# A change to a kernel

A Trainium2 kernel in Tile for eight cores. Each change is traced through the code before it is run; then its result is given, and at the end why.

## The inputs

From the reference program:

~~~python
D_MODEL = 1024
BATCH = 1
SEQ = 512
DEPTH = 2
HEAD_DIM = 64
ROT_DIM = HEAD_DIM // 4
ROPE_THETA = 500000.0
A_Q_HEADS = 8
A_KV_HEADS = 2
A_WINDOW = 128
B_GROUPS = ((128, 1), (512, 4), (2048, 16))
N_B_GROUPS = 3
B_HEADS_PER_GROUP = 4
D_FF = 4 * D_MODEL
PLE_DIM = 256
N_BRANCHES = 2
LN_EPS = 1e-5
DEEPNORM_ALPHA = (2 * DEPTH) ** 0.25
DEEPNORM_BETA = (8 * DEPTH) ** -0.25
A_Q_W = A_Q_HEADS * HEAD_DIM
A_KV_W = A_KV_HEADS * HEAD_DIM
B_HEADS = N_B_GROUPS * B_HEADS_PER_GROUP
B_W = B_HEADS * HEAD_DIM
B_OUT_W = B_HEADS_PER_GROUP * HEAD_DIM
GATE_W = N_BRANCHES * D_MODEL
D_IN = A_Q_W + 2 * A_KV_W + 3 * B_W + GATE_W
IN_SPLITS = (A_Q_W, A_Q_W + A_KV_W, A_Q_W + 2 * A_KV_W,
             A_Q_W + 2 * A_KV_W + B_W, A_Q_W + 2 * A_KV_W + 2 * B_W,
             A_Q_W + 2 * A_KV_W + 3 * B_W)
kernel_name = "hybrid_gated_window_dilated_encoder"
~~~

The reference program's inputs, by name, type and shape, before any split over the cores:

~~~text
x: bfloat16 [1, 512, 1024]
p: bfloat16 [2, 1, 512, 256]
w_in: bfloat16 [2, 1024, 5120]
b_gate: bfloat16 [2, 2048]
a_sink: bfloat16 [2, 8]
w_branch_a: bfloat16 [2, 512, 1024]
w_branch_b: bfloat16 [2, 256, 1024]
w_out: bfloat16 [2, 1024, 1024]
ln1_g: bfloat16 [2, 1024]
ln1_b: bfloat16 [2, 1024]
w_up: bfloat16 [2, 1024, 4096]
w_down: bfloat16 [2, 4096, 1024]
w_ple_gate: bfloat16 [2, 1024, 1024]
b_ple_gate: bfloat16 [2, 1024]
w_ple: bfloat16 [2, 256, 1024]
ln2_g: bfloat16 [2, 1024]
ln2_b: bfloat16 [2, 1024]
~~~

## The kernel

This version passes the check below.

~~~python
import numpy as np
import ml_dtypes
from concourse import mybir
import contextlib
import concourse.bass as bass
BF = mybir.dt.bfloat16
HF = mybir.dt.float16
F32 = mybir.dt.float32
I32 = mybir.dt.int32
AF = mybir.ActivationFunctionType
OP = mybir.AluOpType
AX = ("core_a", "core_b", "hbm")
G = [list(range(8))]
D, SEQ, HD = 1024, 512, 64
ALPHA = float((2 * 2) ** 0.25)
EPS = 1e-5
NEG = -1e30
CH = 256
NC = SEQ // CH
def input_shard_spec():
    return {
        "w_branch_a": (None, None, AX),
        "w_branch_b": (None, None, AX),
        "w_out": (None, None, AX),
        "w_up": (None, None, AX),
        "w_down": (None, AX, None),
        "w_ple_gate": (None, None, AX),
        "w_ple": (None, None, AX),
    }
def _bf(a):
    return np.ascontiguousarray(a).astype(ml_dtypes.bfloat16)
def _tables():
    pos = np.arange(SEQ, dtype=np.float32)
    inv = np.float32(500000.0) ** (-np.arange(0, 16, 2, dtype=np.float32) / np.float32(16))
    ang = pos[:, None] * inv[None, :]
    cos, sin = np.cos(ang), np.sin(ang)
    c = np.ones((HD, SEQ), np.float32)
    s = np.zeros((HD, SEQ), np.float32)
    c[0:8], c[8:16] = cos.T, cos.T
    s[0:8], s[8:16] = sin.T, sin.T
    c, s = np.concatenate([c, c]), np.concatenate([s, s])
    rope = np.stack([c, s], axis=1)
    ropep = np.stack([rope[:, :, p::2] for p in range(2)])
    rm = np.zeros((128, 128), np.float32)
    for h in (0, 64):
        for d in range(8):
            rm[h + d + 8, h + d] = -1.0
            rm[h + d, h + d + 8] = 1.0
    ident = np.eye(128, dtype=np.float32)
    i, j = np.arange(128)[:, None], np.arange(128)[None, :]
    ma = np.zeros((128, 3, 128), np.float32)
    ma[:, 0][j < i] = NEG
    ma[:, 2][j > i] = NEG
    mb = np.zeros((2, 128, 2, 768), np.float32)
    n = np.arange(512)[None, :]
    for p in range(2):
        for e in range(2):
            row = p + 2 * e + 4 * i
            mb[p, :, e, 0:512][np.abs(row - n) > 64] = NEG
            mb[p, :, e, 512:640][np.abs(i - j) > 64] = NEG
            mb[p, :, e, 640:768][(i - j) % 4 != 0] = NEG
    return rope, ropep, rm, ident, ma, mb
def kernel(tc, ins, outs):
    nc = tc.nc
    rope, ropep, rm, ident_np, ma, mb = _tables()
    psp = nc.sync.partition_id()
    pdv = nc.vector.partition_id()
    pgp = nc.gpsimd.partition_id()
    ppe = nc.tensor.partition_id()
    par_gp = pgp % 2
    par_dv = pdv % 2
    par_pe = ppe % 2
    E = mybir.EngineType
    es = contextlib.ExitStack()
    es2 = contextlib.ExitStack()
    with es:
        K1 = es.enter_context(tc.sbuf_pool(name="const", bufs=1))
        WP = es.enter_context(tc.sbuf_pool(name="wts", bufs=1))
        XB = es.enter_context(tc.sbuf_pool(name="xb", bufs=1))
        TP = es.enter_context(tc.sbuf_pool(name="tmp", bufs=2))
        PM = es.enter_context(tc.psum_pool(name="pm", bufs=3))
        PU = es.enter_context(tc.psum_pool(name="pu", bufs=3))
        PT = es.enter_context(tc.psum_pool(name="pt", bufs=2))
        def mm_ps(shape=(128, 512), dt=F32):
            return PM.tile(list(shape), dt, name="mm", tag="mm")
        def u_ps(shape=(128, 512), dt=F32):
            return PU.tile(list(shape), dt, name="up", tag="up")
        def t_ps(shape, dt=HF):
            return PT.tile(list(shape), dt, name="tr", tag="tr")
        cnt = [0]
        def evict(out, in_):
            cnt[0] += 1
            if cnt[0] % 2:
                nc.scalar.activation(out, in_, AF.Copy)
            else:
                nc.vector.tensor_copy(out, in_)
        PACE = {"n": 0, "q": []}
        def hold(load, ref):
            tc.add_manual_dep(load.ins, ref.ins.name, mybir.DependencyInfo(mybir.DependencyClass.Sync, mybir.DependencyReason.DATA),
                              reason="keeps the DMA queue short for the exchanges")
        def ld(out, in_):
            x = nc.sync.dma_start(out=out, in_=in_)
            if PACE["n"] and len(PACE["q"]) >= PACE["n"]:
                hold(x, PACE["q"][-PACE["n"]])
            PACE["q"].append(x)
            return x
        def const(arr, name, dt=HF, eng=None):
            t = K1.tile(list(arr.shape), dt, name=name)
            a = _bf(arr) if dt == BF else arr.astype(np.float16)
            (eng or nc.sync).dma_start(out=t[:], in_=nc.inline_tensor(a, name="c_" + name)[:])
            return t
        es.enter_context(tc.manual_schedule(engines={E.PE, E.DVE, E.Activation, E.Pool, E.SP}))
        xnat = [XB.tile([128, 2, D], BF, name=f"dn{c}") for c in range(2)]
        for t in range(4):
            ld(out=xnat[t // 2][:, t % 2, :], in_=ins["x"][0, t * 128:(t + 1) * 128, :])
            if t == 0:
                identb = const(ident_np, "identb", BF)
        W = [dict() for _ in range(2)]
        def wtile(l, name, shape):
            W[l][name] = WP.tile(list(shape), BF, name=name)
            return W[l][name]
        def load_qkv(l):
            wq = wtile(l, "wq", [128, 8, 768])
            src = ins["w_in"][l].rearrange("(k p) n -> p k n", p=128)
            q0, k0, v0 = 768, 768 + 768, 768 + 1536
            h64 = (psp // 2) * 64
            kv64 = (psp // 4) * 64
            cols = [512 + kv64, k0 + h64, psp * 64, q0 + h64, 640 + kv64, v0 + h64,
                    k0 + 256 + h64, k0 + 512 + h64, q0 + 256 + h64, q0 + 512 + h64,
                    v0 + 256 + h64, v0 + 512 + h64]
            for i, c in enumerate(cols):
                ld(out=wq[:, :, i * 64:(i + 1) * 64], in_=src[:, :, bass.ds(c, 64)])
        def load_gates(l):
            wg = wtile(l, "wg", [128, 8, 256])
            src = ins["w_in"][l].rearrange("(k p) n -> p k n", p=128)
            for i in range(2):
                ld(out=wg[:, :, i * 128:(i + 1) * 128], in_=src[:, :, bass.ds(3072 + 1024 * i + psp * 128, 128)])
        def load_ple(l):
            wpl = wtile(l, "wpl", [128, 2, 128])
            ld(out=wpl[:], in_=ins["w_ple"][l].rearrange("(k p) n -> p k n", p=128))
            pn = wtile(l, "pn", [128, 4, 256])
            ld(out=pn[:], in_=ins["p"][l, 0].rearrange("(t p) n -> p t n", p=128))
        def load_mix(l):
            wa = wtile(l, "wa", [64, 8, 128])
            ld(out=wa[:], in_=ins["w_branch_a"][l].rearrange("(r p) n -> p r n", p=64))
            wb = wtile(l, "wb", [128, 4, 128])
            ld(out=wb[64:128], in_=ins["w_branch_b"][l].rearrange("(r p) n -> p r n", p=64))
            wo = wtile(l, "wo", [128, 8, 128])
            ld(out=wo[:], in_=ins["w_out"][l].rearrange("(k p) n -> p k n", p=128))
        def load_up(l):
            wu = wtile(l, "wu", [128, 8, 512])
            s = ins["w_up"][l].rearrange("(k p) n -> p k n", p=128)
            for k in range(0, 8, 2):
                ld(out=wu[:, k:k + 2, :], in_=s[:, k:k + 2, :])
            wg = wtile(l, "wpg", [128, 8, 128])
            ld(out=wg[:], in_=ins["w_ple_gate"][l].rearrange("(k p) n -> p k n", p=128))
        def load_down(l):
            wd = wtile(l, "wd", [128, 4, D])
            s = ins["w_down"][l].rearrange("(k p) n -> p k n", p=128)
            for k in range(4):
                ld(out=wd[:, k, :], in_=s[:, k, :])
        load_qkv(0)
        rmt = const(rm, "rmt", eng=nc.gpsimd)
        ropet = const(rope, "ropet", eng=nc.gpsimd)
        ropept = K1.tile([128, 2, 256], HF, name="ropept")
        nc.gpsimd.dma_start(out=ropept[:], in_=nc.inline_tensor(ropep.astype(np.float16), name="c_ropep")[bass.ds(par_gp, 1)].squeeze(0))
        ident = const(ident_np, "ident", eng=nc.gpsimd)
        mat = const(ma, "mat", BF, eng=nc.gpsimd)
        sink = K1.tile([128, 2], BF, name="sink")
        nc.gpsimd.dma_start(out=sink[:], in_=ins["a_sink"][:, bass.ds(pgp, 1)].rearrange("l o -> o l").partition_broadcast(128).squeeze(1))
        pv = K1.tile([128, 128], BF, name="pv")
        nc.gpsimd.memset(pv[:], 0.0)
        PCI = {}
        r = 0
        for nm in ("ln1_g", "ln1_b", "ln2_g", "ln2_b", "b_ple_gate", "b_gate"):
            n = 32 if nm == "b_gate" else 16
            nc.gpsimd.dma_start(out=pv[r:r + n, :], in_=ins[nm].rearrange("l (k p) -> (l k) p", p=128))
            PCI[nm] = r
            r += n
        mbt = K1.tile([128, 2, 768], BF, name="mbt")
        ld(out=mbt[:], in_=nc.inline_tensor(_bf(mb), name="c_mb")[bass.ds(psp % 2, 1)].squeeze(0))
        load_gates(0)
        load_ple(0)
        load_mix(0)
        load_up(0)
        onesh = K1.tile([128, 1], HF, name="onesh")
        nc.vector.memset(onesh[:], 1.0 / D)
        onesb = K1.tile([128, 1], BF, name="onesb")
        nc.vector.memset(onesb[:], 1.0 / D)
        zts = K1.tile([128, 2, 128], HF, name="zts")
        nc.vector.memset(zts[:], 0.0)
        snda = XB.tile([64, SEQ], HF, name="snda")
        sndb = XB.tile([128, 256], HF, name="sndb")
        osa = XB.tile([128, 4, 64], HF, name="osa")
        osb = XB.tile([128, 2, 128], HF, name="osb")
        nc.gpsimd.memset(osb[:], 0.0)
        nsink = K1.tile([128, 2], F32, name="nsink")
        nc.gpsimd.tensor_scalar_mul(nsink[:], sink[:], -1.0)
        QZ = {}
        for nm, z0, n in (("qa", 64, 512), ("q0", 0, 256), ("qb1", 64, 256), ("qb2", 0, 256)):
            QZ[nm] = K1.tile([128, n], HF, name=nm)
            nc.gpsimd.memset(QZ[nm][z0:z0 + 64, :], 0.0)
        GB = {}
        for nm, l in (("ln1", 0), ("ln2", 0), ("ln1", 1)):
            GB[(nm, l)] = K1.tile([128, 8, 2], BF, name=f"gb{nm}{l}")
        czs = K1.tile([128, 8, 128], HF, name="czs")
        nc.gpsimd.memset(czs[:], 0.0)
        gbrow = K1.tile([128, D], BF, name="gbrow")
        nc.gpsimd.memset(gbrow[:], 0.0)
        XC = [XB.tile([128, 8, CH], HF, name=f"x_z1{c}") for c in range(NC)]
        for c in range(NC):
            for k0 in range(0, 8, 2):
                tp = (t_ps, mm_ps, u_ps)[(c * 4 + k0 // 2) % 3]((128, 2, CH), BF)
                for k in range(2):
                    for t in range(2):
                        nc.tensor.transpose(tp[:, k, t * 128:(t + 1) * 128], xnat[c][:, t, (k0 + k) * 128:(k0 + k + 1) * 128], identb[:])
                evict(XC[c][:, k0:k0 + 2, :], tp[:])
        ax = XB.tile([128, SEQ], F32, name="ax0")
        KC = {}
        def params():
            nc.gpsimd.dma_start(out=gbrow[0:1, :], in_=ins["ln2_g"][1:2, :])
            nc.gpsimd.dma_start(out=gbrow[32:33, :], in_=ins["ln2_b"][1:2, :])
            pcp = t_ps([128, 128], BF)
            nc.tensor.transpose(pcp[:], pv[:], identb[:])
            pc = KC["pc"] = K1.tile([128, 128], F32, name="pc")
            nc.vector.tensor_copy(pc[:], pcp[:])
            ow = KC["ow"] = K1.tile([128, 14], F32, name="ow")
            nc.vector.tensor_copy(ow[:], pc[:, 0:112].rearrange("p (a k) -> p a k", k=8)[:, :, bass.ds(pdv, 1)].squeeze(2))
            hb = KC["hb"] = K1.tile([128, 6], F32, name="hb")
            nc.vector.tensor_scalar_mul(hb[:], ow[:, 8:14], 0.5)
            hg1 = KC["hg1"] = K1.tile([128, 2], F32, name="hg1")
            nc.vector.tensor_scalar_mul(hg1[:], ow[:, 0:2], 0.5)
            ag = KC["ag"] = K1.tile([128, 8], F32, name="ag")
            nc.vector.tensor_scalar_mul(ag[:], ow[:, 0:8], ALPHA)
            for c in range(NC):
                nc.gpsimd.tensor_scalar_mul(ax[:, c * CH:(c + 1) * CH], XC[c][:, bass.ds(pgp, 1), :].squeeze(1), ALPHA)
            for key, t in GB.items():
                g0, bb0 = PCI[key[0] + "_g"] + 8 * key[1], PCI[key[0] + "_b"] + 8 * key[1]
                nc.gpsimd.tensor_copy(t[:, :, 0], pc[:, g0:g0 + 8])
                nc.gpsimd.tensor_copy(t[:, :, 1], pc[:, bb0:bb0 + 8])
        OWN = {"ln1_g": 0, "ln1_b": 2, "ln2_g": 4, "ln2_b": 6}
        def own(nm, l):
            i = OWN[nm] + l
            return KC["ow"][:, i:i + 1]
        def csb(key, parts):
            n = sum(p[2] for p in parts) // 128
            ps = mm_ps([128, n, 2])
            m = 0
            for out, w, cols in parts:
                for c0 in range(0, cols, 128):
                    for k in range(8):
                        nc.tensor.matmul(ps[:, m, :], w[:, k, c0:c0 + 128], GB[key][:, k, :], start=(k == 0), stop=(k == 7))
                    m += 1
            nc.scalar.activation(czs[:, 0:n, 0], ps[:, :, 0], AF.Copy)
            nc.vector.tensor_copy(czs[:, 0:n, 32], ps[:, :, 1])
            CS["n"] = n
            CS["parts"] = parts
        CS = {}
        def csb_t():
            tp = t_ps([128, CS["n"], 128])
            for m in range(CS["n"]):
                nc.tensor.transpose(tp[:, m, :], czs[:, m, :], ident[:])
            m = 0
            for out, w, cols in CS["parts"]:
                evict(out[:, 0:cols].rearrange("p (a b) -> p a b", b=128), tp[:, m:m + cols // 128, :])
                m += cols // 128
        CC = {}
        def xfer(name, dst, src, **kw):
            sem = CC["sems"].pop()
            inc = CC["cc"].remote_dma_broadcast_einops(dst, src, remote_sem=sem, **kw)
            CC["cc"].wait_inc(sem, inc, acquire=[dst])
        def gather(name, src):
            dst = CC["bufs"][name]
            xfer(name, dst[:] if name != "ob" else dst[64:128], src, repeat="R p f -> S p R f")
            return dst
        LN = {}
        T = CH // 128
        SQ = {}
        def stats_sq(c, y):
            ys = TP.tile([128, CH], BF, name="ys")
            nc.scalar.activation(ys[:], y, AF.Square)
            SQ[c] = (y, ys)
        def stats_pe(tag, c):
            y, ys = SQ[c]
            ps = t_ps([128, 2 * T], F32)
            for i, (s_, o_) in enumerate(((y, onesh), (ys[:], onesb))):
                for t in range(T):
                    nc.tensor.matmul(ps[:, i * T + t:i * T + t + 1], s_[:, t * 128:(t + 1) * 128], o_[:], start=True, stop=True)
            st = TP.tile([128, 2 * T], F32, name="st")
            nc.scalar.activation(st[:], ps[:], AF.Copy)
            gather(f"sg{tag}{c}", st[:])
        def stats_dve(tag, c):
            sg = CC["bufs"][f"sg{tag}{c}"]
            sm = TP.tile([128, 2 * T], F32, name="sm")
            nc.vector.reduce_sum(sm[:], sg[:].rearrange("p r f -> p f r"), axis=mybir.AxisListType.X)
            v = TP.tile([128, T], F32, name="v")
            t1 = TP.tile([128, T], F32, name="nt")
            w = TP.tile([128, T], F32, name="nw")
            vr = TP.tile([128, T], F32, name="nvr")
            r = TP.tile([128, T], F32, name="nr")
            rc = XB.tile([128, T], F32, name=f"rc{tag}{c}")
            rh = XB.tile([128, T], HF, name=f"rh{tag}{c}")
            nc.vector.scalar_tensor_tensor(t1[:], sm[:, 0:T], -1.0, sm[:, 0:T], OP.mult, OP.mult)
            nc.vector.tensor_scalar_mul(zts[:, :, 0], sm[:, 0:T], -1.0)
            nc.vector.tensor_add(v[:], t1[:], sm[:, T:])
            nc.vector.tensor_scalar(v[:], v[:], 0.0, EPS, OP.max, OP.add)
            nc.vector.tensor_scalar(r[:].bitcast(I32), v[:].bitcast(I32), -0.5, 1597463007.0, OP.mult, OP.add)
            nc.vector.tensor_mul(vr[:], v[:], r[:])
            nc.vector.tensor_mul(w[:], vr[:], r[:])
            nc.vector.tensor_scalar(t1[:], w[:], 0.37486049, -1.25083632, OP.mult, OP.add)
            nc.vector.tensor_mul(t1[:], t1[:], w[:])
            nc.vector.scalar_tensor_tensor(rh[:], t1[:], 1.87597716, r[:], OP.add, OP.mult)
            nc.vector.scalar_tensor_tensor(zts[:, :, 32], t1[:], 1.87597716, vr[:], OP.add, OP.mult)
            nc.vector.scalar_tensor_tensor(rc[:], t1[:], 1.87597716, r[:], OP.add, OP.mult)
            LN[(tag, c)] = (None, None, None, rc, rh)
        def stats_bc(tag, c):
            rc, rh = LN[(tag, c)][3:]
            ms = XB.tile([128, CH], HF, name=f"ms{tag}{c}")
            nmu = rstd = None
            if tag != "f":
                nmu = XB.tile([128, CH], F32, name=f"mu{tag}{c}")
                rstd = XB.tile([128, CH], F32, name=f"rstd{tag}{c}")
                pb = mm_ps([128, 2, CH])
                for t in range(T):
                    tl = slice(t * 128, (t + 1) * 128)
                    nc.tensor.matmul(pb[:, 1, tl], zts[:, t, 0:1].to_broadcast([128, 128]), ident[:], start=True, stop=True)
                for t in range(T):
                    tl = slice(t * 128, (t + 1) * 128)
                    nc.tensor.matmul(pb[:, 0, tl], rh[:, t:t + 1].to_broadcast([128, 128]), ident[:], start=True, stop=True)
            tp = t_ps([128, CH])
            for t in range(T):
                nc.tensor.transpose(tp[:, t * 128:(t + 1) * 128], zts[:, t, :], ident[:])
            nc.scalar.activation(ms[:], tp[:], AF.Copy)
            if tag != "f":
                nc.vector.tensor_copy(rstd[:], pb[:, 0, :])
                nc.scalar.activation(nmu[:], pb[:, 1, :], AF.Copy)
            LN[(tag, c)] = (nmu, rstd, ms, rc)
        def normed(out, y, ln, g, b):
            nmu, rstd, ms, rc = ln
            nc.gpsimd.tensor_add(out, y, nmu[:])
            nc.gpsimd.tensor_mul(out, out, rstd[:])
            nc.gpsimd.tensor_scalar(out, out, g, b, OP.mult, OP.add)
        axt = [ax, None]
        CSQ, CSG = None, None
        BUFS = {}
        class Layer:
            pass
        def open_layer(l):
            bufs = {}
            bufs["oa"] = XB.tile([64, 8, SEQ], HF, name="oa")
            bufs["ob"] = XB.tile([128, 8, 256], HF, name="ob")
            for c in range(NC):
                for nm in ("mx", "y"):
                    bufs[f"{nm}{c}"] = XB.tile([128, 8, CH], HF, name=f"x_{nm}{c}")
                bufs[f"r{c}"] = XB.tile([128, 8, CH], HF, name=f"x_r{c}")
                bufs[f"z{c}"] = XB.tile([128, 8, CH], HF, name=f"x_z{l}{c}")
                for t in ("a", "b" if l == 0 else "f"):
                    bufs[f"sg{t}{c}"] = XB.tile([128, 8, 2 * T], F32, name=f"sg{t}{c}")
            BUFS[l] = bufs
            CC["cc"] = es2.enter_context(tc.collective(replica_groups=G, shared_outs=[t[:] if n != "ob" else t[64:128] for n, t in bufs.items()], sems=14))
            CC["sems"] = list(CC["cc"].sems)
            CC["bufs"] = bufs
        QK = {}
        def qkv_tiles():
            QK["k1"] = XB.tile([128, SEQ], HF, name="k1")
            QK["k2"] = XB.tile([128, 256], HF, name="k2")
            QK["v1"] = XB.tile([128, 4, 128], HF, name="v1")
            QK["v2"] = XB.tile([128, 2, 128], HF, name="v2")
            QK["v2f"] = XB.tile([128, 256], HF, name="v2f")
        PR = {}
        def pgeo(g, c):
            nat = g < 3
            n = CH if nat else CH // 2
            os_ = slice(c * n, (c + 1) * n)
            pes = slice(0, CH) if nat else bass.ds(par_pe, 128, step=2)
            return nat, n, os_, pes
        def pmain(l, g, c):
            nat, n, os_, pes = pgeo(g, c)
            ps = PR["ps", g, c] = mm_ps()
            for k in range(8):
                KC["ref"] = nc.tensor.matmul(ps[:, 0:n], W[l]["wq"][:, k, g * 128:(g + 1) * 128], XC[c][:, k, pes],
                                             start=(k == 0), stop=(l == 0 and k == 7))
        def praw(l, g, c):
            nat, n, os_, pes = pgeo(g, c)
            ps = PR["ps", g, c]
            raw = PR["raw", g, c] = QK["v2f"][:, os_] if g == 5 else XB.tile([128, CH], HF, name=f"raw{(2 * g + c) % 4 if l == 0 else g % 3}")[:, 0:n]
            if l == 0:
                nc.scalar.activation(raw, ps[:, 0:n], AF.Copy)
            else:
                nmu, rstd, ms, rc = LN[("b", c)]
                nc.tensor.matmul(ps[:, 0:n], KC["csq"][:, g * 128:(g + 1) * 128], ms[:, pes], start=False, stop=True)
                if g == 2:
                    nc.scalar.activation(raw, ps[:, 0:n], AF.Copy)
                    return
                rs = rstd[:] if nat else rstd[:, bass.ds(par_dv, 128, step=2)]
                nc.vector.tensor_mul(raw, ps[:, 0:n], rs)
        def prope(l, g, c):
            nat, n, os_, pes = pgeo(g, c)
            raw = PR["raw", g, c]
            cs = slice(c * CH, (c + 1) * CH)
            if g == 2:
                tp = t_ps([128, 2, 128])
                for t in range(2):
                    nc.tensor.transpose(tp[:, t, :], raw[:, t * 128:(t + 1) * 128], ident[:])
                if l == 0:
                    nc.scalar.activation(QK["v1"][:, 2 * c:2 * c + 2, :], tp[:], AF.Copy)
                else:
                    for t in range(2):
                        nc.scalar.activation(QK["v1"][:, 2 * c + t, :], tp[:, t, :], AF.Copy, scale=LN[("b", c)][3][:, t:t + 1])
                return
            if g == 5:
                if c == NC - 1:
                    tp = t_ps([128, 2, 128])
                    for e in range(2):
                        nc.tensor.transpose(tp[:, e, :], QK["v2f"][:, e::2], ident[:])
                    nc.scalar.activation(QK["v2"][:], tp[:], AF.Copy)
                return
            pr = u_ps()
            nc.tensor.matmul(pr[:, 0:n], rmt[:], raw, start=True, stop=True)
            tab = ropet if nat else ropept
            t1 = TP.tile([128, CH], HF, name="t1")
            (nc.gpsimd if l else nc.vector).tensor_mul(t1[:, 0:n], raw, tab[:, 0, os_])
            t2 = TP.tile([128, CH], HF, name="t2")
            nc.vector.tensor_mul(t2[:, 0:n], pr[:, 0:n], tab[:, 1, os_])
            p2 = slice(c * 128, (c + 1) * 128)
            if g == 0:
                nc.vector.tensor_add(QK["k1"][:, cs], t1[:, 0:n], t2[:, 0:n])
            elif g == 1:
                nc.vector.tensor_add(QZ["qa"][0:64, cs], t1[0:64, 0:n], t2[0:64, 0:n])
                sl = bass.ds(par_dv, 128, step=2)
                nc.vector.tensor_add(QZ["q0"][64:128, p2], t1[64:128, sl], t2[64:128, sl])
            elif g == 3:
                nc.vector.tensor_add(QK["k2"][:, p2], t1[:, 0:n], t2[:, 0:n])
            else:
                nc.vector.tensor_add(QZ["qb1"][0:64, p2], t1[0:64, 0:n], t2[0:64, 0:n])
                nc.vector.tensor_add(QZ["qb2"][64:128, p2], t1[64:128, 0:n], t2[64:128, 0:n])
        GT = {}
        def gate(l, i, c):
            ps = mm_ps()
            for k in range(8):
                nc.tensor.matmul(ps[:, 0:CH], W[l]["wg"][:, k, i * 128:(i + 1) * 128], XC[c][:, k, :], start=(k == 0), stop=(l == 0 and k == 7))
            dst = GT["gt"][:, i, c * CH:(c + 1) * CH]
            b = KC["hb"][:, 2 + 2 * l + i:3 + 2 * l + i]
            if l == 0:
                nc.scalar.activation(dst, ps[:, 0:CH], AF.Tanh, bias=b, scale=0.5)
            else:
                nmu, rstd, ms, rc = LN[("b", c)]
                nc.tensor.matmul(ps[:, 0:CH], KC["csg"][:, i * 128:(i + 1) * 128], ms[:], start=False, stop=True)
                z = TP.tile([128, CH], F32, name="zg")
                nc.vector.tensor_mul(z[:], ps[:, 0:CH], rstd[:])
                nc.scalar.activation(dst, z[:], AF.Tanh, bias=b, scale=0.5)
        def ple_t(l, k):
            if k == 0:
                GT["pT"] = XB.tile([128, 2, SEQ], HF, name="pT")
            tp = t_ps([128, 512], BF)
            for t in range(4):
                nc.tensor.transpose(tp[:, t * 128:(t + 1) * 128], W[l]["pn"][:, t, k * 128:(k + 1) * 128], identb[:])
            evict(GT["pT"][:, k, :], tp[:])
        def ple_mm(l):
            plh = GT["plh"] = XB.tile([128, SEQ], F32, name="plh")
            ps = mm_ps()
            for k in range(2):
                nc.tensor.matmul(ps[:], W[l]["wpl"][:, k, :], GT["pT"][:, k, :], start=(k == 0), stop=(k == 1))
            nc.scalar.activation(plh[:], ps[:], AF.Copy, scale=0.5)
        AT = {}
        def S_a(l, t):
            lo, hi = max(0, t - 1), min(4, t + 2)
            n = (hi - lo) * 128
            sp = u_ps()
            nc.tensor.matmul(sp[:, 0:n], QZ["qa"][:, t * 128:(t + 1) * 128], QK["k1"][:, lo * 128:hi * 128], start=True, stop=True)
            ss = XB.tile([128, 386], F32, name=f"ss{t}")
            nm = TP.tile([128, 1], F32, name="nm")
            mk = mat[:, lo - t + 1:hi - t + 1, :].rearrange("p a b -> p (a b)")
            nc.gpsimd.tensor_copy(ss[:, n:n + 1], nsink[:, l:l + 1])
            nc.vector.tensor_tensor_reduce(ss[:, 0:n], sp[:, 0:n], mk, -0.125, nsink[:, l:l + 1], OP.add, OP.min, nm[:])
            p_ = XB.tile([128, 386], HF, name=f"pa{t}")
            if t == 0:
                AT["dena"] = XB.tile([128, 4], F32, name="dena")
            nc.scalar.activation(p_[:, 0:n + 1], ss[:, 0:n + 1], AF.Exp, bias=nm[:], scale=-1.0, accum_out=AT["dena"][:, t:t + 1])
            AT["a", t] = (p_, lo, hi)
        def T_a(t, act=False):
            p_, lo, hi = AT["a", t]
            n = (hi - lo) * 128
            tp = t_ps([128, 384])
            for j in range(hi - lo):
                nc.tensor.transpose(tp[:, j * 128:(j + 1) * 128], p_[:, j * 128:(j + 1) * 128], ident[:])
            pt = XB.tile([128, 384], HF, name=f"pta{t}")
            if act:
                nc.scalar.activation(pt[:, 0:n], tp[:, 0:n], AF.Copy)
            else:
                nc.vector.tensor_copy(pt[:, 0:n], tp[:, 0:n])
            AT["pa", t] = pt
        def V_a(t):
            p_, lo, hi = AT["a", t]
            pt = AT["pa", t]
            op = AT["oa", t] = mm_ps([128, 64])
            for j in range(hi - lo):
                nc.tensor.matmul(op[:], pt[:, j * 128:(j + 1) * 128], QK["v1"][:, lo + j, 0:64], start=(j == 0), stop=(j == hi - lo - 1))
            den = AT["dena"][:, t:t + 1]
            nc.vector.reciprocal(den, den)
            nc.scalar.activation(osa[:, t, :], op[:], AF.Copy, scale=den)
        def O_a():
            tp = t_ps([64, 512])
            for t in range(4):
                nc.tensor.transpose(tp[:, t * 128:(t + 1) * 128], osa[:, t, :], ident[:])
            nc.scalar.activation(snda[:], tp[:], AF.Copy)
            gather("oa", snda[:])
        def O_b():
            tp = t_ps([128, 256])
            for e in range(2):
                nc.tensor.transpose(tp[:, e * 128:(e + 1) * 128], osb[:, e, :], ident[:])
            nc.vector.tensor_copy(sndb[64:128, :], tp[64:128, :])
            gather("ob", sndb[64:128, :])
        def S_b(e):
            cl = slice(e, 256, 2)
            sp = u_ps()
            nc.tensor.matmul(sp[:], QZ["q0"][:, cl], QK["k1"][:], start=True, stop=True)
            sp2 = mm_ps()
            nc.tensor.matmul(sp2[:, 0:128], QZ["qb1"][:, cl], QK["k2"][:, cl], start=True, stop=True)
            nc.tensor.matmul(sp2[:, 128:256], QZ["qb2"][:, cl], QK["k2"][:, cl], start=True, stop=True)
            ss = TP.tile([128, 768], F32, name="ssb")
            nm = TP.tile([128, 2], F32, name="nmb")
            nc.vector.tensor_tensor_reduce(ss[:, 0:512], sp[:], mbt[:, e, 0:512], -0.125, 3e38, OP.add, OP.min, nm[:, 0:1])
            nc.vector.tensor_tensor_reduce(ss[:, 512:768], sp2[:, 0:256], mbt[:, e, 512:768], -0.125, nm[:, 0:1], OP.add, OP.min, nm[:, 1:2])
            p_ = TP.tile([128, 768], HF, name="pb")
            den = TP.tile([128, 1], F32, name="denb")
            nc.scalar.activation(p_[:], ss[:], AF.Exp, bias=nm[:, 1:2], scale=-1.0, accum_out=den[:, 0:1])
            AT["b", e] = (p_, den)
        def T_b(e):
            p_, den = AT["b", e]
            tp = t_ps([128, 768])
            for j in range(6):
                nc.tensor.transpose(tp[:, j * 128:(j + 1) * 128], p_[:, j * 128:(j + 1) * 128], ident[:])
            pt = TP.tile([128, 768], HF, name="ptb")
            nc.vector.reciprocal(den[:, 0:1], den[:, 0:1])
            nc.vector.tensor_copy(pt[:], tp[:])
            AT["pb", e] = pt
        def V_b(e):
            p_, den = AT["b", e]
            pt = AT["pb", e]
            op = mm_ps([128, 64])
            for j in range(6):
                v = QK["v1"][:, j, 64:128] if j < 4 else QK["v2"][:, e, (j - 4) * 64:(j - 3) * 64]
                nc.tensor.matmul(op[:], pt[:, j * 128:(j + 1) * 128], v, start=(j == 0), stop=(j == 5))
            nc.scalar.activation(osb[:, e, 64:128], op[:], AF.Copy, scale=den[:, 0:1])
        MA = {}
        def mix_a(l, c):
            pa = u_ps()[:, 0:CH]
            for R in range(8):
                nc.tensor.matmul(pa, W[l]["wa"][:, R, :], CC["bufs"]["oa"][:, R, c * CH:(c + 1) * CH], start=(R == 0), stop=(R == 7))
            m1 = MA[c] = XB.tile([128, CH], F32, name=f"m1{c}")
            nc.vector.scalar_tensor_tensor(m1[:], GT["gt"][:, 0, c * CH:(c + 1) * CH], 1.0, pa, OP.add, OP.mult)
        def mix_b(l, c):
            pb = mm_ps()
            pbv = pb[:, 0:CH].rearrange("m (i e q) -> m q e i", e=2, q=2)
            for q in range(2):
                for h in range(4):
                    R = 2 * h + q
                    rhs = CC["bufs"]["ob"][64:128, R, :].rearrange("p (e i) -> p e i", e=2)[:, :, c * 64:(c + 1) * 64]
                    nc.tensor.matmul(pbv[:, q], W[l]["wb"][64:128, h, :], rhs, start=(h == 0), stop=(h == 3))
            m2 = TP.tile([128, CH], F32, name="m2")
            nc.vector.scalar_tensor_tensor(m2[:], GT["gt"][:, 1, c * CH:(c + 1) * CH], 1.0, pb[:, 0:CH], OP.add, OP.mult)
            mx = XB.tile([128, CH], HF, name=f"mx{c}")
            nc.vector.tensor_add(mx[:], MA[c][:], m2[:])
            gather(f"mx{c}", mx[:])
        Y, AXG = {}, {}
        def make_axg(l, c):
            if c == 0:
                AXG[l] = XB.tile([128, SEQ], F32, name="axg")
            cs = slice(c * CH, (c + 1) * CH)
            nc.gpsimd.tensor_scalar_mul(AXG[l][:, cs], axt[l][:, cs], own("ln1_g", l))
        WO = {}
        def wout_main(l, c):
            cs = slice(c * CH, (c + 1) * CH)
            M = CC["bufs"][f"mx{c}"]
            ps = WO[c] = mm_ps()
            for k in range(8):
                nc.tensor.matmul(ps[:, 0:CH], W[l]["wo"][:, k, :], M[:, k, :], start=(k == 0), stop=(k == 7))
        def wout_fin(l, c):
            cs = slice(c * CH, (c + 1) * CH)
            ps = WO[c]
            yg = XB.tile([128, CH], HF, name=f"yg{c}")
            nc.vector.scalar_tensor_tensor(yg[:], ps[:, 0:CH], KC["hg1"][:, l:l + 1], AXG[l][:, cs], OP.mult, OP.add)
            gather(f"y{c}", yg[:])
            y = Y[c] = XB.tile([128, CH], HF, name=f"y{c}")
            nc.vector.scalar_tensor_tensor(y[:], ps[:, 0:CH], 0.5, axt[l][:, cs], OP.mult, OP.add)
            stats_sq(c, y[:])
        UP, U, PG = {}, {}, {}
        def up_main(l, c, j):
            ps = UP[c, j] = u_ps()
            X = CC["bufs"][f"y{c}"]
            for i in range(2):
                f = 2 * j + i
                for k in range(8):
                    KC["ref"] = nc.tensor.matmul(ps[:, i * CH:(i + 1) * CH], W[l]["wu"][:, k, f * 128:(f + 1) * 128], X[:, k, :], start=(i == 0 and k == 0), stop=False)
        def up_fin(l, c):
            nmu, rstd, ms, rc = LN[("a", c)]
            u = U[c] = XB.tile([128, 4, CH], HF, name=f"u{c}")
            for j in range(2):
                ps = UP[c, j]
                for i in range(2):
                    f = 2 * j + i
                    nc.tensor.matmul(ps[:, i * CH:(i + 1) * CH], KC["csu"][:, f * 128:(f + 1) * 128], ms[:], start=False, stop=(i == 1))
                rr = TP.tile([128, 2, CH], HF, name="rr")
                nc.vector.scalar_tensor_tensor(rr[:], ps[:].rearrange("p (a b) -> p a b", a=2), 0.0,
                                               rstd[:].unsqueeze(1).to_broadcast([128, 2, CH]), OP.max, OP.mult)
                nc.scalar.activation(u[:, 2 * j:2 * j + 2, :], rr[:], AF.Square)
        def pg_main(l, c):
            ps = PG[c] = mm_ps()
            X = CC["bufs"][f"y{c}"]
            for k in range(8):
                nc.tensor.matmul(ps[:, 0:CH], W[l]["wpg"][:, k, :], X[:, k, :], start=(k == 0), stop=False)
        def pg_fin(l, c):
            nmu, rstd, ms, rc = LN[("a", c)]
            ps = PG[c]
            nc.tensor.matmul(ps[:, 0:CH], KC["csp"][:], ms[:], start=False, stop=True)
            z = TP.tile([128, CH], F32, name="zp")
            nc.vector.tensor_mul(z[:], ps[:, 0:CH], rstd[:])
            th = PG["th", c] = XB.tile([128, CH], F32, name=f"th{c}")
            nc.scalar.activation(th[:], z[:], AF.Tanh, bias=KC["hb"][:, l:l + 1], scale=0.5)
        REST, RESTG = {}, {}
        def rest_a(l, c):
            cs = slice(c * CH, (c + 1) * CH)
            if c == 0:
                REST[l] = XB.tile([128, SEQ], F32, name="rest")
                RESTG[l] = XB.tile([128, SEQ], F32, name="restg")
            normed(REST[l][:, cs], Y[c][:], LN[("a", c)], KC["ag"][:, l:l + 1], KC["ag"][:, 2 + l:3 + l])
        def rest_b(l, c):
            cs = slice(c * CH, (c + 1) * CH)
            r = REST[l][:, cs]
            th = PG["th", c]
            nc.vector.scalar_tensor_tensor(th[:], th[:], 1.0, GT["plh"][:, cs], OP.add, OP.mult)
            nc.gpsimd.tensor_add(r, r, th[:])
            nc.gpsimd.tensor_scalar_mul(RESTG[l][:, cs], r, own("ln2_g", l))
        def down_g(l, c):
            dn = XB.tile([128, 8, CH], HF, name=f"dn{c}")
            for S in range(0, 8, 2):
                ps = mm_ps()
                for i in range(2):
                    for f in range(4):
                        nc.tensor.matmul(ps[:, i * CH:(i + 1) * CH], W[l]["wd"][:, f, (S + i) * 128:(S + i + 1) * 128], U[c][:, f, :], start=(f == 0), stop=(f == 3))
                evict(dn[:, S:S + 2, :].rearrange("p a b -> p (a b)"), ps[:])
                if S < 6:
                    yield
            rv = CC["bufs"][f"r{c}"]
            xfer(f"r{c}", rv[:], dn[:], rearrange="R p S f -> S p R f")
            yield
        Z = {}
        def red(l, c):
            cs = slice(c * CH, (c + 1) * CH)
            rv = CC["bufs"][f"r{c}"]
            ps = mm_ps()
            for R in range(8):
                nc.tensor.matmul(ps[:, 0:CH], ident[:], rv[:, R, :], start=(R == 0), stop=(R == 7))
            zg = XB.tile([128, CH], HF, name=f"zg{c}")
            nc.vector.scalar_tensor_tensor(zg[:], ps[:, 0:CH], own("ln2_g", l), RESTG[l][:, cs], OP.mult, OP.add)
            gather(f"z{c}", zg[:])
            z = Z[c] = XB.tile([128, CH], HF, name=f"z{c}")
            nc.vector.tensor_add(z[:], ps[:, 0:CH], REST[l][:, cs])
            stats_sq(c, z[:])
        OT = {}
        def out_main(c, t):
            X = CC["bufs"][f"z{c}"]
            for h in range(2):
                ps = OT[c, t, h] = (mm_ps, u_ps)[t]()
                for k in range(4):
                    nc.tensor.matmul(ps[:, k * 128:(k + 1) * 128], X[:, 4 * h + k, t * 128:(t + 1) * 128], ident[:], start=(k == 0), stop=False)
        def out_fin(c, t):
            nmu, rstd, ms, rc = LN[("f", c)]
            if t == 0:
                OT["o", c] = XB.tile([128, 2, D], BF, name=f"dn{c}")
            ot = OT["o", c][:, t, :]
            for h in range(2):
                ps = OT[c, t, h]
                nc.tensor.matmul(ps[:], ms[:, t * 128:(t + 1) * 128], gbrow[:, h * 512:(h + 1) * 512], start=False, stop=True)
                o = ot[:, h * 512:(h + 1) * 512]
                if h == 0:
                    nc.scalar.activation(o, ps[:], AF.Copy, scale=rc[:, t:t + 1])
                else:
                    nc.vector.tensor_scalar_mul(o, ps[:], rc[:, t:t + 1])
            r0 = c * CH + t * 128
            nc.sync.dma_start(out=outs[0][0, r0:r0 + 128, :], in_=ot)
        KC["csq"] = K1.tile([128, 768], HF, name="csq")
        KC["csg"] = K1.tile([128, 256], HF, name="csg")
        KC["csu"] = K1.tile([128, 512], HF, name="csu")
        KC["csp"] = K1.tile([128, 128], HF, name="csp")
        def run(g, n=99):
            for _ in range(n):
                if next(g, "end") == "end":
                    return
        open_layer(0)
        qkv_tiles()
        seq = [(g, c) for g in range(6) for c in range(NC)]
        extra = {5: lambda: S_a(0, 0), 6: lambda: S_a(0, 1), 7: lambda: (S_a(0, 2), T_a(0)), 8: lambda: (S_a(0, 3), T_a(1)),
                 9: lambda: (V_a(0), T_a(2)), 10: lambda: (V_a(1), prope(0, 4, 1)), 11: lambda: (S_b(0), T_a(3), S_b(1), V_a(2))}
        for i, (g, c) in enumerate(seq):
            pmain(0, g, c)
            praw(0, g, c)
            if 2 <= i < 11:
                prope(0, *seq[i - 2])
            if i == 7:
                params()
            if i in extra:
                extra[i]()
        GT["gt"] = XB.tile([128, 2, SEQ], HF, name="gt")
        for l in range(2):
            first = l == 0
            last = l == 1
            csu = lambda: csb(("ln1", l), ((KC["csu"], W[l]["wu"], 512), (KC["csp"], W[l]["wpg"], 128)))
            csq = lambda: csb(("ln2", 0), ((KC["csq"], W[1]["wq"], 768), (KC["csg"], W[1]["wg"], 256)))
            if first:
                prope(0, 5, 1); V_a(3)
                gate(0, 0, 0); T_b(0); O_a(); T_b(1); gate(0, 1, 0); V_b(0); V_b(1)
                gate(0, 0, 1)
            else:
                gate(1, 0, 1); V_b(0); V_b(1)
            O_b()
            make_axg(l, 0); make_axg(l, 1)
            mix_a(l, 0)
            mix_a(l, 1)
            gate(l, 1, 1)
            mix_b(l, 0)
            mix_b(l, 1)
            csu()
            ple_t(l, 0); ple_t(l, 1)
            csb_t()
            wout_main(l, 0)
            wout_fin(l, 0)
            wout_main(l, 1)
            stats_pe("a", 0)
            wout_fin(l, 1)
            ple_mm(l)
            stats_pe("a", 1)
            up_main(l, 0, 0)
            if first:
                load_down(0)
                hold(PACE["q"][-4], KC["ref"])
                load_qkv(1)
                load_gates(1)
                PACE["n"] = 2
                load_ple(1)
                load_mix(1)
            up_main(l, 0, 1)
            stats_dve("a", 0)
            stats_bc("a", 0)
            rest_a(l, 0)
            pg_main(l, 0)
            up_fin(l, 0)
            pg_fin(l, 0)
            rest_b(l, 0)
            up_main(l, 1, 0)
            run(down_g(l, 0))
            stats_dve("a", 1)
            up_main(l, 1, 1)
            stats_bc("a", 1)
            rest_a(l, 1)
            pg_main(l, 1)
            up_fin(l, 1)
            pg_fin(l, 1)
            if first:
                load_up(1)
                csq()
            tb = "f" if last else "b"
            red(l, 0)
            if first:
                csb_t()
            d1 = down_g(l, 1)
            run(d1, 1)
            stats_pe(tb, 0)
            rest_b(l, 1)
            run(d1)
            if first:
                XC = [CC["bufs"][f"z{c}"] for c in range(NC)]
                qkv_tiles()
                axt[1] = XB.tile([128, SEQ], F32, name="ax0")
                GT["gt"] = XB.tile([128, 2, SEQ], HF, name="gt")
                load_down(1)
                stats_dve("b", 0)
                pmain(1, 0, 0); pmain(1, 1, 0)
                stats_bc("b", 0)
                praw(1, 0, 0); praw(1, 1, 0)
                pmain(1, 2, 0); prope(1, 0, 0)
                red(l, 1)
                praw(1, 2, 0); prope(1, 1, 0)
                pmain(1, 3, 0); prope(1, 2, 0)
                stats_pe("b", 1)
                praw(1, 3, 0)
                pmain(1, 4, 0); prope(1, 3, 0); praw(1, 4, 0)
                pmain(1, 5, 0); prope(1, 4, 0); praw(1, 5, 0)
                stats_dve("b", 1)
                S_a(1, 0)
                gate(1, 0, 0); gate(1, 1, 0)
                T_a(0, True)
                es2.close()
                pmain(1, 0, 1); V_a(0); pmain(1, 1, 1)
                stats_bc("b", 1)
                open_layer(1)
                praw(1, 0, 1); praw(1, 1, 1)
                pmain(1, 3, 1); prope(1, 0, 1); prope(1, 1, 1); praw(1, 3, 1)
                pmain(1, 4, 1); S_a(1, 1); S_a(1, 2); prope(1, 3, 1); praw(1, 4, 1)
                pmain(1, 2, 1); S_a(1, 3); prope(1, 4, 1); T_a(1, True); praw(1, 2, 1)
                S_b(0); S_b(1)
                pmain(1, 5, 1); prope(1, 2, 1); T_a(2); praw(1, 5, 1)
                V_a(1); T_a(3); T_b(0); V_a(2); V_a(3); T_b(1); prope(1, 5, 1); O_a()
                normed(axt[1][:, 0:CH], Z[0][:], LN[("b", 0)], KC["ag"][:, 4:5], KC["ag"][:, 6:7])
                normed(axt[1][:, CH:], Z[1][:], LN[("b", 1)], KC["ag"][:, 4:5], KC["ag"][:, 6:7])
            else:
                stats_dve("f", 0)
                out_main(0, 0); out_main(0, 1)
                stats_bc("f", 0)
                out_fin(0, 0); out_fin(0, 1)
                red(l, 1)
                stats_pe("f", 1)
                stats_dve("f", 1)
                out_main(1, 0); out_main(1, 1)
                stats_bc("f", 1)
                out_fin(1, 0); out_fin(1, 1)
                es2.close()
~~~

## The check

Each version is built for the chip and then run in the instruction-level simulator with its race detector on. The run must end, and the outputs must be finite and agree with the reference within bounds. A version can fail by a data race, a semaphore race, a deadlock, NaN or inf, wrong values, a read of memory that it has not written, or a refusal by the build. The simulator fills memory that was never written with NaN and refuses most reads of bytes that still belong to an earlier tile. Tile gives a tile its slot at its first write; tiles of one tag take their slots in the order in which the code first writes them, while other ready work may be reordered; a deadlock over slots is found when the kernel is built.

## Change 1, to the kernel above

~~~diff
--- before.py
+++ after.py
@@ -758,7 +758,6 @@
             up_fin(l, 1)
             pg_fin(l, 1)
             if first:
-                load_up(1)
                 csq()
             tb = "f" if last else "b"
             red(l, 0)
@@ -774,34 +773,37 @@
                 qkv_tiles()
                 axt[1] = XB.tile([128, SEQ], F32, name="ax0")
                 GT["gt"] = XB.tile([128, 2, SEQ], HF, name="gt")
-                load_down(1)
                 stats_dve("b", 0)
                 pmain(1, 0, 0); pmain(1, 1, 0)
                 stats_bc("b", 0)
-                praw(1, 0, 0); praw(1, 1, 0)
-                pmain(1, 2, 0); prope(1, 0, 0)
+                pmain(1, 2, 0)
+                praw(1, 0, 0); praw(1, 1, 0); praw(1, 2, 0)
                 red(l, 1)
-                praw(1, 2, 0); prope(1, 1, 0)
-                pmain(1, 3, 0); prope(1, 2, 0)
+                prope(1, 0, 0); pmain(1, 3, 0); prope(1, 1, 0)
                 stats_pe("b", 1)
-                praw(1, 3, 0)
-                pmain(1, 4, 0); prope(1, 3, 0); praw(1, 4, 0)
-                pmain(1, 5, 0); prope(1, 4, 0); praw(1, 5, 0)
+                praw(1, 3, 0); pmain(1, 4, 0); prope(1, 2, 0); praw(1, 4, 0)
+                pmain(1, 5, 0); prope(1, 3, 0); praw(1, 5, 0)
+                gate(1, 0, 0)
+                prope(1, 4, 0); S_a(1, 0)
                 stats_dve("b", 1)
-                S_a(1, 0)
-                gate(1, 0, 0); gate(1, 1, 0)
+                gate(1, 1, 0)
+                es2.close()
+                pmain(1, 0, 1)
+                load_up(1)
+                hold(PACE["q"][-5], KC["ref"])
+                load_down(1)
+                pmain(1, 1, 1)
                 T_a(0, True)
-                es2.close()
-                pmain(1, 0, 1); V_a(0); pmain(1, 1, 1)
                 stats_bc("b", 1)
                 open_layer(1)
-                praw(1, 0, 1); praw(1, 1, 1)
-                pmain(1, 3, 1); prope(1, 0, 1); prope(1, 1, 1); praw(1, 3, 1)
-                pmain(1, 4, 1); S_a(1, 1); S_a(1, 2); prope(1, 3, 1); praw(1, 4, 1)
-                pmain(1, 2, 1); S_a(1, 3); prope(1, 4, 1); T_a(1, True); praw(1, 2, 1)
-                S_b(0); S_b(1)
-                pmain(1, 5, 1); prope(1, 2, 1); T_a(2); praw(1, 5, 1)
-                V_a(1); T_a(3); T_b(0); V_a(2); V_a(3); T_b(1); prope(1, 5, 1); O_a()
+                pmain(1, 2, 1); V_a(0)
+                praw(1, 0, 1); praw(1, 1, 1); praw(1, 2, 1)
+                pmain(1, 3, 1); prope(1, 0, 1); praw(1, 3, 1); prope(1, 1, 1)
+                pmain(1, 4, 1); prope(1, 2, 1); prope(1, 3, 1); praw(1, 4, 1)
+                pmain(1, 5, 1); S_a(1, 1); prope(1, 4, 1); praw(1, 5, 1)
+                S_a(1, 2)
+                S_b(0); S_b(1); T_a(1); S_a(1, 3); prope(1, 5, 1)
+                T_a(2); V_a(1); T_b(0); V_a(2); T_a(3); T_b(1); V_a(3); O_a()
                 normed(axt[1][:, 0:CH], Z[0][:], LN[("b", 0)], KC["ag"][:, 4:5], KC["ag"][:, 6:7])
                 normed(axt[1][:, CH:], Z[1][:], LN[("b", 1)], KC["ag"][:, 4:5], KC["ag"][:, 6:7])
             else:
~~~

### Trace

1. Hunks in order.
 - Hunk 1 drops `load_up(1)` ahead of `csq()`; tags `wu` and `wpg`, SP queue.
 - Hunk 2, chunk 0: `load_down(1)` leaves its place. `pmain(1, 2, 0)` now precedes the three `praw` calls, `red(l, 1)` follows them, and `prope` calls slide later. Tags: `mm` (3), `up` (3), `tr` (2), `raw0..2` (1 each).
 - `gate(1, 0, 0)` and `S_a(1, 0)` move before `stats_dve("b", 1)`, and `es2.close()` moves before `pmain(1, 0, 1)`.
 - `load_up(1)`, `hold(PACE["q"][-5], KC["ref"])` and `load_down(1)` come after `pmain(1, 0, 1)`.
 - Chunk 1: `pmain(1, 1, 1)`, `T_a(0, True)`, `stats_bc("b", 1)`, `open_layer(1)`, `pmain(1, 2, 1); V_a(0)`, then three `praw` calls; the attention calls are reordered.

2. Moved loads. Does anything read layer 1's `wu` before it is loaded? `csq` names only `W[1]["wq"]` and `W[1]["wg"]`; the first reader of layer 1's `wu` and `wpg` is `csu()` after `mix_b(1, 1)`, later than the loads. The last old readers of `wu`, `up_main(0, ...)`, and of `wd`, `down_g(0, 1)`, are written earlier. `load_up` appends four pieces of `wu` and one of `wpg`, so index -5 is the first of these five. `KC["ref"]` is then the last matmul of `pmain(1, 0, 1)`, whose inputs are `wq` and `XC[0..1]`, not these loads. The dependency points one way and closes.

3. `es2.close()` earlier. Are layer 0 transfers still to be issued? The last is `gather("sgb1", ...)` in `stats_pe("b", 1)`, and its reader `stats_dve("b", 1)` is also ahead of the close. `z1` was gathered in `red(l, 1)`. No `xfer` falls between the close and `open_layer(1)`; the next is `O_a()`. This place closes.

4. `raw` slots, one each, by `g % 3` for layer 1. Chunk 0 writes raw0, raw1, raw2 for g=0,1,2. `praw(1, 3, 0)` reuses raw0 after `prope(1, 0, 0)`; `praw(1, 4, 0)` reuses raw1 after `prope(1, 1, 0)`. In chunk 1, raw0 was last read by `prope(1, 3, 0)`, raw1 by `prope(1, 4, 0)`, raw2 by `prope(1, 2, 0)`, all earlier. Then g=3 follows `prope(1, 0, 1)` and g=4 follows `prope(1, 1, 1)`. Every reader precedes the next writer.

5. Attention inputs. `S_a(1, 0)` reads `qa` 0:128 and `k1` 0:256, written by `prope(1, 1, 0)` and `prope(1, 0, 0)`. `S_a(1, 1)` reads `k1` 0:384 after `prope(1, 0, 1)`. `V_a(0)` reads `v1` blocks 0 and 1 from `prope(1, 2, 0)`, and `pta0` from `T_a(0, True)`. `S_b` needs g=0, 1, 3, 4 of chunk 1, all roped by then. `V_a(1)` reads block 2 of `v1` after `prope(1, 2, 1)`. `V_b` reads `v2` after `prope(1, 5, 1)`. No operand is used before its writer.

6. `mm` banks in chunk 0. `PM` has `bufs=3`, and `mm_ps` always passes `tag="mm"`.
 - `pmain(1, 0, 0)` holds one slot, `pmain(1, 1, 0)` a second, `pb` of `stats_bc("b", 0)` the third.
 - `pmain(1, 2, 0)` is a fourth tile. Must it wait for the first tile, whose last read is the later `praw(1, 0, 0)`?
 - Only under strict rotation. In the original, `pmain(1, 0, 1)`, `V_a(0)`, `pmain(1, 1, 1)`, `pb` is also four tiles with the first still open, so a slot is reused once its own tile is released, whatever the rotation.
 - Here `pb` is released by `nc.vector.tensor_copy(rstd[:], pb[:, 0, :])` and `nc.scalar.activation(nmu[:], pb[:, 1, :], AF.Copy)`, neither depending on a later line.
 - So `pmain(1, 2, 0)` gets that bank, and the three `praw` calls empty all three before `red(l, 1)`.

7. `mm` banks for the rest of chunk 0. `red`, g=3, g=4, g=5 and two gates each take one and evict it before `pmain(1, 0, 1)`, so occupancy there is zero.

8. `mm` banks in chunk 1.
 - `pmain(1, 0, 1)`: slot 0 held. Its group is open (`stop=(l == 0 and k == 7)` is false for l=1), and its only reader is `praw(1, 0, 1)`.
 - `pmain(1, 1, 1)`: slot 1 held until `praw(1, 1, 1)`.
 - `T_a(0, True)` uses `tr` only.
 - `stats_bc("b", 1)`: `pb` in slot 2, released by its two copies.
 - `pmain(1, 2, 1)`: slot 2 taken, held until `praw(1, 2, 1)`.
 - `V_a(0)`: `op = AT["oa", t] = mm_ps([128, 64])` asks for a fourth slot. The smaller shape does not help, since the tag's three slots are shared by all its tiles. No live tile can be dropped.

9. Can a slot free before `V_a(0)` writes `op`? The earliest release is `praw(1, 0, 1)`. It first issues `nc.tensor.matmul(ps[:, 0:n], KC["csq"][...], ms[:, pes], start=False, stop=True)`, then the VectorE multiply reads `ps`. That matmul is on TensorE, behind `V_a(0)`'s matmuls in code order. `tc.manual_schedule(engines={E.PE, ...})` puts TensorE under the written order, and the Trainium skill states that MATMULs start and complete in program order. So `op` waits on a release that needs a matmul queued behind it: a cycle. The original avoided it by placing `V_a(0)` between `pmain(1, 0, 1)` and `pmain(1, 1, 1)`, with `op` evicted by the `osa` activation before `pb` was requested.

10. Remaining places. After the three `praw` calls, each `mm` tile would be evicted before the third following one. `up` tiles are taken by `prope`, `S_a` and `S_b` and read at once. The `TP` tiles `pb`, `ssb` and `ptb` come in pairs for e=0 and 1 under `bufs=2`. No second cycle appears.

11. Weighing. Loads, the close, the `raw` slots and the attention inputs are all ordered. The fault is four live `mm` tiles in three banks at `V_a(0)`, with the releasing matmul behind the waiting one on the same engine. It does not depend on timing and would be met when slots are assigned, before any run. The forecast is a slot deadlock found at build.

Verdict before the run: it deadlocks (chance of passing: 4 in 100).

### Result

The version deadlocked.

~~~text
concourse.bass_interp.DeadlockException: Deadlock detected!
Tile mm_1612 (needed by I-1613, InstMatmult from kernel.py::498) is waiting for a slot of tag 'mm' (without tag= or offset=, a tile's tag is its name) of pool 'pm' (bufs=3); all of that tag's slots are held by mm_1538, mm_1559, mm_1603.
If the tiles on a line above must be live at the same time, raise bufs= for their tag or give some of them another tag.
Core 0, ins I-1614, InstMatmult from kernel.py::498 deadlocked waiting for instruction I-1613, InstMatmult from kernel.py::498 to start in instruction I-1614
Core 0, ins I-1616, InstActivation from kernel.py::501 deadlocked waiting for instruction I-1614, InstMatmult from kernel.py::498 to complete in instruction I-1616
Core 0, ins I-1618, InstMatmult from kernel.py::391 deadlocked waiting for instruction I-1614, InstMatmult from kernel.py::498 to start in instruction I-1618
Core 0, ins I-1619, InstTensorTensor from kernel.py::396 deadlocked waiting for instruction I-1618, InstMatmult from kernel.py::391 to complete in instruction I-1619
Core 0, ins I-1621, InstMatmult from kernel.py::391 deadlocked waiting for instruction I-1618, InstMatmult from kernel.py::391 to start in instruction I-1621
Core 0, ins I-1622, InstTensorTensor from kernel.py::396 deadlocked waiting for instruction I-1621, InstMatmult from kernel.py::391 to complete in instruction I-1622
Core 0, ins I-1622, InstTensorTensor from kernel.py::396 deadlocked waiting for instruction I-1619, InstTensorTensor from kernel.py::396 to start in instruction I-1622
Core 0, ins I-1624, InstMatmult from kernel.py::391 deadlocked waiting for instruction I-1621, InstMatmult from kernel.py::391 to start in instruction I-1624
Core 0, ins I-1625, InstActivation from kernel.py::393 deadlocked waiting for instruction I-1624, InstMatmult from kernel.py::391 to complete in instruction I-1625
Core 0, ins I-1625, InstActivation from kernel.py::393 deadlocked waiting for instruction 
~~~

## Trying a fix

Steps 8 and 9 found it: mm_1538, mm_1559 and mm_1603 are the tiles of pmain(1, 0, 1), pmain(1, 1, 1) and pmain(1, 2, 1), mm_1612 is V_a(0)'s op. V_a(0) must precede the third projection, while only two accumulators are open.

~~~diff
--- before.py
+++ after.py
@@ -797,5 +797,5 @@
                 stats_bc("b", 1)
                 open_layer(1)
-                pmain(1, 2, 1); V_a(0)
+                V_a(0); pmain(1, 2, 1)
                 praw(1, 0, 1); praw(1, 1, 1); praw(1, 2, 1)
                 pmain(1, 3, 1); prope(1, 0, 1); praw(1, 3, 1); prope(1, 1, 1)
~~~

After stats_bc("b", 1) its pb is released by two copies, so op takes that bank; the osa activation empties it and pmain(1, 2, 1) can follow. At most three mm tiles are live. V_a(0)'s inputs pta0 and v1 blocks 0 and 1 are already written. The later raw, up and tr uses recount cleanly. The remaining risk is a race at the earlier close or the moved loads, which the deadlock would have hidden; it looks small. Chance of passing: 90 in 100.

The patched version passed the check.

The patched version passed, which confirms that no deadlock is left and that the check finds no second fault behind it; it was not run on a chip. The patch cures the fault and keeps the change. It gives up starting `pmain(1, 2, 1)` before `osa` has emptied `op`. "V_a(0) must precede the third projection" is too strong: a place right after `praw(1, 0, 1)`, which empties a slot, would also do.

## Why change 1 failed

A tile holds its slot until its last user is done, and the tag's tiles share three slots whatever their shape. A request for a fourth is safe only if one holder can be released without work queued behind that request on the same engine. The rule comes from the code and the build's message. Before the change the evictions of `op` and then of `pb` each needed no later line, so at most three tiles were open at once.

On a chip. The build stops while the instructions are being ordered, so no program exists and nothing reaches a chip.

The trace in hindsight. The forecast was right, and steps 8 and 9 decided it. Step 1 is false where it says that `es2.close()` moves before `pmain(1, 0, 1)`: it stood before that call already, and what moved across it is `T_a(0, True)`, with `load_up(1)` and `load_down(1)`. Step 2 lists `XC[0..1]` as an input where `pmain(1, 0, 1)` reads only `XC[1]`. Neither slip bears on the forecast. The conclusion of step 6 for chunk 0 holds, since the message stops only at `V_a(0)` and the patched version, which passed, keeps `pmain(1, 2, 0)` after `stats_bc("b", 0)`. That pass also settles the doubts of steps 2 to 5 for the check.

To carry over. When a matmul tile is opened earlier under a fixed engine order, count the tiles of its tag still open at each later request, and, where they fill the tag's slots, check that one is released without any work queued behind that request on the same engine.
